# Transformer layer mixing gated delta and linear attention, with gated feed-forward

A Trainium2 kernel in Tile, and a series of changes to it. Each change is traced through the code, then its result is given.

The kernel projects normalised tokens, runs gated-delta and gated-linear-attention heads as Python generators, projects the mixed heads and adds the residual, and ends with a SiLU-gated feed-forward network and a final norm. Weights stream in as granules: a DMA into `raw`, a split into high and low float32r parts on the Activation and Vector engines, then units of matmuls into PSUM banks. `up_block` forms each block with seven products per pair of tiles, into four `d` banks for an even block and four `m` banks for an odd one, and evacuates them through closures in `late`. A modelled clock decides when a generator is stepped, and so the issue order on each engine; flags, `need` and `acquire` order the Python side, while data dependencies and tile slots order the engines. SBUF tiles for the split activations are recycled through the list `places`.

## The inputs

The reference program's inputs, by name, type and shape:

~~~text
x: float32 [1, 512, 2048]
meta_tokens: float32 [16, 2048]
attn_norm_w: float32 [1, 2048]
w_in: float32 [1, 2048, 7200]
gdn_conv_w: float32 [1, 4, 3072]
gdn_a_log: float32 [1, 8]
gdn_dt_bias: float32 [1, 8]
gdn_norm_w: float32 [1, 128]
gla_gate_w2: float32 [1, 16, 512]
gla_gate_b: float32 [1, 512]
gla_norm_w: float32 [1, 256]
w_out: float32 [1, 2048, 2048]
ffn_norm_w: float32 [1, 2048]
w_gate: float32 [1, 2048, 5632]
w_up: float32 [1, 2048, 5632]
w_down: float32 [1, 5632, 2048]
final_norm_w: float32 [2048]
~~~

## The kernel

This version passes the check below. Parts that the changes do not touch are left out, as marked.

~~~python
import math
from contextlib import ExitStack
import concourse.bass as bass
import concourse.tile as tile
from concourse import mybir
from concourse.masks import make_identity
from concourse._compat import with_exitstack
F32 = mybir.dt.float32
F32R = mybir.dt.float32r
I32 = mybir.dt.int32
AF = mybir.ActivationFunctionType
ALU = mybir.AluOpType
AX = mybir.AxisListType.X
PSUM = bass.MemoryType.PSUM
DRAM = bass.MemoryType.DRAM
P = 128
D = 2048
KT = D // P
NM = 16
T = 512
NT = T // P
L = NM + T
HL = L // 2
DFF = 5632
EPS = 1e-6
GH, DK = 8, 128
LH = 4
O_Q, O_K, O_V, O_Z, O_A = 0, 1024, 2048, 3072, 4096
O_LQ, O_LK, O_LV, O_LR, O_LO = 4112, 4624, 5136, 6160, 7184
NCH = 5
AR = 21
TB = 11
RAW = 2
WB = 3
DMA_NS = (500, 3500)
SEM_NS = 200
WARM = 9
ORDER = "q0 k0 a0 v0 q1 k1 v1 q2 k2 v2 q3 k3 v3 Q0 V0 V1 Q1 V2 V3 z0 z1 z2 z3 R0 R1 R2 R3"
ZC = 1
EAGER = 1
LATE = 3
SPARE = 2
LIM = 6500
SP_CONV = 2
SP_GLA = 2
SQ = 1
SG = 1
INV = 2
PTB = 8
UB = 3
N2S = 22
KBLK = (12, 12, 10, 6, 4)
CS = [NM] + [P] * 4
CO = [0] + [NM + P * i for i in range(4)]
class Clock:
    now = 0.0
    last = None
    dma = 0.0
    chain = 0.0
class Paced:
    def __init__(self, eng, clock, fixed, rate):
        self.eng, self.clock, self.fixed, self.rate = eng, clock, fixed, rate
        self.end = 0.0
    def __getattr__(self, name):
        f, ck = getattr(self.eng, name), self.clock
        def issue(*args, **kw):
            out = kw.get("out", args[0] if args else None)
            if name == "dma_start":
                ck.dma = max(ck.dma + DMA_NS[0], ck.chain + DMA_NS[1])
            elif self.rate is None:
                n = math.prod(out.shape[1:])
                cost = n / 2.4 * (1 if kw.get("rhs", out).dtype == F32R else 4) + 4
                ck.now += cost
                ck.chain = max(ck.chain, ck.now) + SEM_NS
            elif hasattr(out, "shape"):
                hop = SEM_NS - 60 if ck.last is not self else 0
                ck.last = self
                self.end = max(self.end, ck.now, ck.chain + hop) + self.fixed + math.prod(out.shape[1:]) / self.rate
                ck.chain = self.end + 60
            return f(*args, **kw)
        return issue
# ... lines 82 to 86 left out
):
    nc = tc.nc
    clock = Clock()
    V, A, G, PE, SP = (Paced(*a) for a in (
# ... lines 91 to 93 left out
    LN_EXP = "natural_log_exp_and_others"
    def pool(stack, name, **kw):
        return stack.enter_context(tc.tile_pool(name=name, bufs=kw.pop("bufs", 1), **kw))
# ... lines 97 to 106 left out
    def pd(name):
        return psD.tile([P, 512], F32, name=name, tag="d")
    def pm(name):
        return psM.tile([P, 512], F32, name=name, tag="m")
    live, promised = [0], [0]
    def ta(name, w=L):
        live[0] += 1
        return ar.tile([P, 536], F32, name=name, tag="a")[:, 0:w]
    def tb(name, dt=F32):
        return mx.tile([P, 2, P], dt, name=name, tag="b", bufs=TB)
    def two(ap):
        return ap.rearrange("p (h c) -> p h c", h=2)
    def flat(ap):
        return ap.rearrange("p a b -> p (a b)")
    tasks = []
    lim = [LIM]
    def tick():
        for t in list(tasks):
            if max(V.end, A.end) > clock.now + lim[0]:
                break
            if t[1] <= clock.now:
                step(t)
        clock.chain = clock.now
    def step(t):
        clock.chain = clock.now
        clock.dma = 0.0
        t[1] = math.inf
        try:
            t[1] = (next(t[0]) or 0) + max(clock.chain, clock.dma)
        except StopIteration:
            tasks.remove(t)
    def spawn(gen):
        tasks.append([gen, 0])
    def drain():
        while tasks:
            clock.now += 500
            tick()
    def need(ok):
        stop = clock.now + 1e6
        while not ok():
            assert clock.now < stop
            clock.now += 200
            tick()
    hooks = []
    flags = set()
    def until(f):
        while f not in flags:
            yield
    def free(n):
        live[0] -= n
    def room(n, spare):
        while live[0] + n > AR - spare:
            yield
    def room_now(n):
        promised[0] -= n
        need(lambda: live[0] + n <= AR)
    held = {}
    def acquire(tag, n=1):
        while held.get(tag, 0) >= n:
            yield
        held[tag] = held.get(tag, 0) + 1
    def release(tag):
        held[tag] -= 1
    granules = []
    state = {"dma": 0, "split": 0}
    def grow(i):
        while len(granules) <= i and jobs:
            next_job()
    def fetch(i, eng=A):
        grow(i)
        while state["dma"] <= min(i, len(granules) - 1):
            g = granules[state["dma"]]
            pl, tag, n = g.get("place", (None, "raw", RAW))
            g["raw"] = (pl or wp).tile([P, g["kk"], g["cols"]], F32, name="raw", tag=tag, bufs=n)
            for ap, c in g["loads"]:
                eng.dma_start(out=g["raw"][:, :, c:c + ap.shape[-1]], in_=ap)
            state["dma"] += 1
    def split(i):
        grow(i)
        while state["split"] <= min(i, len(granules) - 1):
# ... lines 187 to 194 left out
            h = wp.tile([P, g["kk"], g["cols"]], F32R, name="wh", tag="wh", bufs=WB)
            l = wp.tile([P, g["kk"], g["cols"]], F32R, name="wl", tag="wl", bufs=WB)
# ... lines 197 to 218 left out
    ident = const.tile([P, P], F32, name="ident")
    make_identity(nc, ident)
    onesR = const.tile([P, P], F32R, name="onesR")
    ones = onesR.bitcast(F32)
    one_c = const.tile([P, 1], F32, name="one_c")
    V.memset(one_c, 1.0)
    V.tensor_copy(out=onesR, in_=one_c.to_broadcast([P, P]))
    eps_c = const.tile([P, 1], F32, name="eps_c")
    V.memset(eps_c, EPS)
    eps_q = const.tile([P, 1], F32, name="eps_q")
    V.memset(eps_q, EPS * DK)
    colA = const.tile([P, P], F32, name="colA")
    colB = const.tile([P, 8], F32, name="colB")
    rowsA, rowsB = mx.tile([P, P], F32, name="rowsA"), tb("rowsB")
    rowsB = flat(rowsB)[:, 0:P]
    mt = [mx.tile([P, 4, 2, P], F32, name="nt", tag="nt", bufs=2).rearrange("p a b c -> p (a b c)") for _ in range(2)]
# ... lines 235 to 242 left out
    tri = mx.tile([P, P], F32, name="tri")
    suR = mx.tile([P, P], F32R, name="suR")
    su = suR.bitcast(F32)
    hi64 = mx.tile([P, 1], F32, name="hi64")
    rowm = mx.tile([P, NCH], F32, name="rowm")
    bd32 = mx.tile([P, P], F32, name="bd32")
    lm = {s: mx.tile([P, 64], F32, name=f"lm{s}") for s in (1, 2, 4, 8, 16, 32, 64)}
    alog_b = mx.tile([P, GH], F32, name="alog_b")
    dtb_b = mx.tile([P, GH], F32, name="dtb_b")
    z64 = mx.tile([P, 2, P], F32, name="z64")
    z128 = mx.tile([P, 2, P], F32, name="z128")
    idd = dram.tile([33, 32], F32, name="idd", tag="idd", bufs=1)
    ntms = [mx.tile([32, 2, 32], F32, name=f"ntm{i}") for i in range(2)]
    def t_consts():
# ... lines 257 to 267 left out
        def blocks(dst, step, w):
            n, m = dst.shape[1:]
            G.affine_select(out=dst, in_=ones[:, 0:n * m].rearrange("p (n m) -> p n m", m=m),
                            pattern=[[-step, n], [0, m]], compare_op=ALU.is_ge, fill=0.0, base=0, channel_multiplier=1)
            G.affine_select(out=dst, in_=dst, pattern=[[step, n], [0, m]], compare_op=ALU.is_ge, fill=0.0,
                            base=w - 1, channel_multiplier=-1)
# ... lines 274 to 290 left out
        flags.add("consts")
    def rstd_of(dst, ssq, n):
        A.activation(out=dst, in_=ssq, func=AF.Ln, bias=eps_c[0:ssq.shape[0]], scale=1.0 / n)
        A.activation(out=dst, in_=dst, func=AF.Exp, scale=-0.5)
    def row_bcast(*jobs):
        for _, cols, dg in jobs:
            n, t = cols.shape
            V.tensor_tensor(out=dg[0:n, 0:t * n].rearrange("p (t n) -> p t n", n=n),
                            in0=ident[0:n, None, 0:n].to_broadcast([n, t, n]),
                            in1=cols.unsqueeze(2).to_broadcast([n, t, n]), op=ALU.mult)
        yield
        for dst, cols, dg in jobs:
            n, t = cols.shape
            ps = pm("rb")
            mm(out=ps[:, 0:t * n], lhsT=ones[0:n, :], rhs=dg[0:n, 0:t * n], start=True, stop=True)
            V.tensor_copy(out=dst, in_=ps[:, 0:t * n])
    nA = [npA.tile([P, 8, L], F32R, name=f"nA{i}") for i in range(2)]
    nB = [npB.tile([P, 8, L], F32R, name=f"nB{i}") for i in range(2)]
    def nk(k):
        return [(nA if k < 8 else nB)[i][:, k % 8, :] for i in range(2)]
    R1 = const.tile([P, L], F32, name="R1")
    xv = x.rearrange("b (t p) d -> p (b t) d", p=P)
    ssq = const.tile([P, NT, 4], F32, name="ssq")
    ssm4 = const.tile([NM, 4], F32, name="ssm4")
    ssm = const.tile([NM, 1], F32, name="ssm")
    rs4 = const.tile([P, NT], F32, name="rs4")
    xq = [[ta(f"x{g}_{t}", 512) for t in range(NT)] for g in range(4)]
    def load_x(g):
        for t in range(NT):
            SP.dma_start(out=xq[g][t], in_=xv[:, t, 512 * g:512 * g + 512])
    def n_meta():
        mps = pm("mps")
        for k in range(KT):
            PE.transpose(out=mps[:, NM * k:NM * k + NM], in_=mt[k // 8][0:NM, P * (k % 8):P * (k % 8) + P],
                         identity=ident[0:NM, 0:NM])
        mtmp = flat(tb("mtmp")).rearrange("p (k c) -> p k c", c=NM)
        V.tensor_tensor(out=mtmp, in0=mps[:, 0:256].rearrange("p (k c) -> p k c", c=NM),
                        in1=aw.unsqueeze(2).to_broadcast([P, KT, NM]), op=ALU.mult)
        for i, n in enumerate((nA, nB)):
            A.copy(out=n[0][:, :, 0:NM], in_=mtmp[:, 8 * i:8 * i + 8, :])
            V.tensor_tensor(out=n[1][:, :, 0:NM], in0=mtmp[:, 8 * i:8 * i + 8, :],
                            in1=n[0][:, :, 0:NM].bitcast(F32), op=ALU.subtract)
    n_done = [0]
    def n_tile(k):
        ps = pm("xT")
        for t in range(NT):
            PE.transpose(out=ps[:, P * t:P * t + P], in_=xq[k // 4][t][:, P * (k % 4):P * (k % 4) + P],
                         identity=ident)
        h, l = nk(k)
        A.activation(out=h[:, NM:L], in_=ps, func=AF.Copy, scale=aw[:, k:k + 1])
        V.scalar_tensor_tensor(out=l[:, NM:L], in0=ps, scalar=aw[:, k:k + 1], in1=h[:, NM:L].bitcast(F32),
                               op0=ALU.mult, op1=ALU.subtract)
        n_done[0] = k + 1
    def junk():
        return mx.tile([P, L], F32, name="sg1", tag="sg1", bufs=SG)[:, 0:512]
    def x_sq(g, t):
        A.activation(out=junk(), in_=xq[g][t], func=AF.Square, accum_out=ssq[:, t, g:g + 1])
    def m_sq(g):
        A.activation(out=junk()[0:NM], in_=mt[g // 2][0:NM, 512 * (g % 2):512 * (g % 2) + 512], func=AF.Square,
                     accum_out=ssm4[:, g:g + 1])
    def t_norm():
        V.tensor_reduce(out=rs4, in_=ssq, axis=AX, op=ALU.add)
        V.tensor_reduce(out=ssm, in_=ssm4, axis=AX, op=ALU.add)
        rstd_of(rs4, rs4, D)
        rstd_of(ssm, ssm, D)
        yield
        yield from row_bcast((R1[:, 0:NM], ssm, mx.tile([P, L], F32, name="dg", tag="sg1", bufs=SG)),
                             (R1[:, NM:L], rs4, mx.tile([P, L], F32, name="dg", tag="sq", bufs=SQ)))
        flags.add("R1")
    w_in_v = w_in[0].rearrange("(k p) c -> p k c", p=P)
    def job(loads, evac, full=True, cols=256, mw=P, kk=4, after=None, mid=None, begin=None, hv=None):
        nct = max(1, cols // P)
        hv = hv or ([(0, HL), (HL, L)] if full else [(NM, L)])
# ... lines 364 to 387 left out
    def r1_evac(dst):
        def ev(ct, ps, a, b):
            V.tensor_tensor(out=dst[ct][:, a:b], in0=ps, in1=R1[0:ps.shape[0], a:b], op=ALU.mult)
        return ev
    tokc = mx.tile([P, NCH, 32], F32, name="tokc")
    gT = mx.tile([P, NCH, GH], F32, name="gT")
    gTH = mx.tile([P, NCH, GH], F32R, name="gTH")
    gTL = mx.tile([P, NCH, GH], F32R, name="gTL")
    bT = mx.tile([P, NCH, GH], F32, name="bT")
    t1 = mx.tile([P, NCH, GH], F32, name="t1")
    t2 = mx.tile([P, NCH, GH], F32, name="t2")
    nea = mx.tile([P, GH], F32, name="nea")
    exg = mx.tile([P, 3, NCH, GH], F32, name="exg")
    neg_egc = mx.tile([P, NCH, GH], F32, name="neg_egc")
    abT = mx.tile([64, L], F32, name="abT")
    def ab_job():
        hv = [(0, HL), (HL, L)]
        bank = []
        def split_ab(raw):
            w = wp.tile([P, 8, 64], F32R, name="wab", tag="wh", bufs=WB)
            A.copy(out=w[:, :, 0:32], in_=raw)
            V.tensor_tensor(out=w[:, :, 32:64], in0=raw, in1=w[:, :, 0:32].bitcast(F32), op=ALU.subtract)
            return (w,)
# ... lines 411 to 463 left out
    OM = [None] * 16
    mixd = dram.tile([KT, P, T], F32, name="mixd", tag="mixd", bufs=1)
    def sigmoid(dst, src):
        A.activation(out=dst, in_=src, func=AF.Exp, scale=-1.0)
        A.activation(out=dst, in_=dst, func=AF.Ln, bias=one_c)
        A.activation(out=dst, in_=dst, func=AF.Exp, scale=-1.0)
    def t_silu(t, w):
        yield from acquire("sg1", SG)
        sg = mx.tile([P, L], F32, name="sg1", tag="sg1", bufs=SG)[:, 0:w]
        sigmoid(sg, t)
        yield
        V.tensor_tensor(out=t, in0=t, in1=sg, op=ALU.mult)
        release("sg1")
    def squares(t, w):
        sH = mx.tile([P, L], F32R, name="sqH", tag="sqH", bufs=SQ)[:, 0:w]
        sL = mx.tile([P, L], F32R, name="sqL", tag="sqL", bufs=SQ)[:, 0:w]
        sq = mx.tile([P, L], F32, name="sq", tag="sq", bufs=SQ)[:, 0:w]
        A.activation(out=sq, in_=t, func=AF.Square)
        A.copy(out=sH, in_=sq)
        V.tensor_tensor(out=sL, in0=sq, in1=sH.bitcast(F32), op=ALU.subtract)
        return sq, (sH, sL)
    pres = {}
    def gdn_job(j, gi):
        def begin():
            room_now(2)
            pres[j, gi] = [ta("pre", L + 3) for _ in range(2)]
            for p_ in pres[j, gi]:
                G.memset(p_[:, 0:3], 0.0)
        def ev(ct, ps, a, b):
            V.tensor_tensor(out=pres[j, gi][ct][:, 3 + a:3 + b], in0=ps, in1=R1[:, a:b], op=ALU.mult)
        hv = ((NM - 4, 270), (270, L)) if gi == 0 else None
        job([((O_Q, O_K, O_V)[gi] + 256 * j, 256, 0)], ev, begin=begin, hv=hv,
            after=lambda: flags.add(("pre", j, gi)))
# ... lines 497 to 532 left out
    def blk(ap, odd):
        return ap.rearrange("p h (a b c) -> p h a b c", a=2, b=2)[:, :, :, odd, :]
    def t_pair(j):
# ... lines 536 to 545 left out
        dn = dram.tile([34, 32, 32], F32, name="dn", tag="dn")
        dy = dram.tile([34, 33, 32], F32, name="dy", tag="dy")
        yield from acquire("nt", 2)
        nt = mx.tile([P, 4, 2, P], F32, name="nt", tag="nt", bufs=2)
        ntm = ntms[j % 2]
        PTs = []
        def decays(c):
            n = CS[c]
            g2 = []
            for gx in (gTH, gTL):
                t = tb("g2", F32R)
                G.tensor_tensor(out=t[0:n, :, 0:n], in0=tri[0:n, None, 0:n].to_broadcast([n, 2, n]),
                                in1=gx[0:n, c, hs:hs + 2].bitcast(F32).unsqueeze(2).to_broadcast([n, 2, n]),
                                op=ALU.mult)
                g2.append(t)
            return g2
        g2 = decays(0)
        yield
        for c in range(NCH):
# ... lines 565 to 596 left out
            if c > 0:
                pt = mx.tile([P, 2, P], F32, name="pt", tag="pt", bufs=PTB)
# ... lines 599 to 611 left out
        bl = mx.tile([102, 32, 32], F32, name="bl", tag="bl")
        y = mx.tile([102, 11, 32], F32, name="y", tag="y")
        tmp = mx.tile([102, 128], F32, name="tmp", tag="tmp")
# ... lines 615 to 635 left out
        yc = mx.tile([P, 8, 32], F32, name="yc", tag="yc")
        xc = mx.tile([P, 8, 32], F32, name="xc", tag="xc")
        ym = mx.tile([32, 2, 32], F32, name="ym", tag="ym")
# ... lines 639 to 644 left out
        S = mx.tile([P, 2, P], F32, name="S", tag="S")
        ready = {}
        def prepare(c):
            n, o = CS[c], CO[c]
            if c > 0:
                i = c - 1
                yx = mx.tile([P, 2, 320], F32, name="yx", tag="yx", bufs=2)
# ... lines 652 to 731 left out
        def t_prepare():
            for h in range(2):
                yield from until(("conv", j, 2, h))
            for c in range(NCH):
                if c > 1:
                    yield from until(("scanned", j, c - 2))
                yield from prepare(c)
                yield
                if c == NCH - 1:
                    free(2)
                flags.add(("prepared", j, c))
# ... lines 743 to 776 left out
    def gate_job(base, j, **kw):
        def begin():
            room_now(2)
            zss[base, j] = [ta("zt", T) for _ in range(2)]
        def ev(ct, ps, a, b):
            V.tensor_tensor(out=zss[base, j][ct], in0=ps, in1=R1[:, a:b], op=ALU.mult)
        kw.setdefault("after", lambda: flags.add(("z", base, j)))
        job([((O_Z if base == 0 else O_LR) + 256 * j, 256, 0)], ev, full=False, begin=begin, **kw)
# ... lines 785 to 798 left out
    def gla_qk_job(j):
        def beginq():
            room_now(4)
            lqk[j] = [ta("lq", T) for _ in range(2)], [ta("lk") for _ in range(2)]
        def evq(ct, ps, a, b):
            V.scalar_tensor_tensor(out=lqk[j][0][ct], in0=ps, scalar=float(DK) ** -0.5, in1=R1[:, a:b],
                                   op0=ALU.mult, op1=ALU.mult)
        def evk(ct, ps, a, b):
            V.tensor_tensor(out=lqk[j][1][ct][:, a:b], in0=ps, in1=R1[:, a:b], op=ALU.mult)
        job([(O_LQ + 256 * j, 256, 0)], evq, full=False, begin=beginq)
        job([(O_LK + 256 * j, 256, 0)], evk, after=lambda: flags.add(("lk", j)))
    def gla_v_job(h):
        def begin():
            room_now(2)
            lvs[h] = [ta("lv") for _ in range(2)]
        def ev(ct, ps, a, b):
            V.tensor_tensor(out=lvs[h][ct][:, a:b], in0=ps, in1=R1[:, a:b], op=ALU.mult)
        job([(O_LV + 256 * h, 256, 0)], ev, begin=begin, after=lambda: flags.add(("lv", h)))
    def t_gla(h):
# ... lines 818 to 852 left out
        kst = mx.tile([P, 4, 2, P], F32, name="nt", tag="nt", bufs=2).rearrange("p a b c -> p (a b c)")
# ... lines 854 to 889 left out
        tot = mx.tile([P, 4], F32, name="tot", tag="tot", bufs=2)
# ... lines 891 to 904 left out
        def by_token(c):
            n, o = CS[c], CO[c]
            pt = pm("lT")
            for i, t in enumerate((k, v[0], v[1])):
                PE.transpose(out=pt[0:n, P * i:P * i + P], in_=t[:, o:o + n], identity=ident)
            kt, vf = flat(tb("lkt")), flat(tb("lvt"))
            A.copy(out=kt[0:n, 0:P], in_=pt[0:n, 0:P])
            A.copy(out=vf[0:n], in_=pt[0:n, P:3 * P])
            tok[c] = kt, vf
        S = flat(tb("lS"))
# ... lines 915 to 944 left out
    def mix_tile(k, pl, stage):
        h, l = (pl.tile([P, T], F32R, name=f"m{q}{k}") for q in "HL")
        SP.dma_start(out=stage, in_=mixd[k])
        def f():
            A.copy(out=h, in_=stage)
            V.tensor_tensor(out=l, in0=stage, in1=h.bitcast(F32), op=ALU.subtract)
            mH[k], mL[k] = h, l
        return f
    def mix_tiles(ks, pl, stage, done):
        pend = []
        ks = list(ks)
        while ks or pend:
            while ks and len(pend) < 3:
                k = ks.pop(0)
                pend.append((mix_tile(k, pl, stage()), clock.now + DMA_NS[1]))
                clock.dma = 0.0
            f, t = pend.pop(0)
            while clock.now < t:
                yield
            f()
            done()
            yield
    def low_done():
        sNA.close()
        mixA = hbox["mixA"] = pool(sMA, "mixA", side="right")
        def stage():
            return ta("mst", T)
        def t_mixA():
            yield from room(3, 0)
            yield from mix_tiles(range(8), mixA, stage, lambda: free(1))
        spawn(t_mixA())
    jobs = ORDER.split()
    tiles = dict(q=2, k=2, v=2, a=0, Q=4, V=2, z=2, R=2)
    def next_job():
        gates = [o for o in jobs if o[0] in "zR"]
        ready = [o for o in gates if (("scanned", int(o[1]), ZC) if o[0] == "z" else ("levels", int(o[1]))) in flags]
        others = [o for o in jobs if o[0] not in "zR"]
        if ready and len(ready) >= (EAGER if len(others) > LATE else 9):
            o = ready[0]
        elif others and (not ready or live[0] + promised[0] + tiles[others[0][0]] <= AR - SPARE):
            o = others[0]
        else:
# ... lines 987 to 990 left out
        if o[0] in "qkv":
            gdn_job(j, "qkv".index(o[0]))
        elif o[0] == "a":
            ab_job()
        elif o[0] == "Q":
            gla_qk_job(j)
        elif o[0] == "V":
            gla_v_job(j)
        else:
# ... lines 1000 to 1003 left out
    w_out_v = w_out[0].rearrange("(k p) c -> p k c", p=P)
    hbox = {}
    def tok_major(banks, wv, kbase, ktot, cb, pairs, done, new, used=lambda k: None):
        for g in range(ktot // 2):
            def unit(t, i, g=g):
                def f(wh, wl):
                    k = 2 * g + i
                    if k == 0:
                        banks[t] = new()
                    ts = slice(P * t, P * t + P)
                    need(lambda: pairs(k))
                    hi, lo = pairs(k)
                    for pi, (lhs, mov) in enumerate(((hi, wh), (lo, wh), (hi, wl))):
                        mm(out=banks[t], lhsT=lhs[:, ts], rhs=mov[:, i, :],
                           start=(k == 0 and pi == 0), stop=(k == ktot - 1 and pi == 2))
                    if t == NT - 1:
                        used(k)
                    if k == ktot - 1:
                        done(t, cb, banks[t])
                return f
            granules.append(dict(
                loads=[(wv[:, kbase + 2 * g:kbase + 2 * g + 2, 512 * cb:512 * cb + 512], 0)], kk=2, cols=512,
                units=[unit(t, i) for t in range(NT) for i in range(2)], after=None))
    places = []
    def place():
        pl, tag = places.pop(0)
        return pl.tile([P, T], F32R, name="pl", tag=tag), (pl, tag)
    def t_places(n):
        while len(places) < n:
            yield
    def wo_used(k):
        places.extend([(mix_pool(k), f"m{q}{k}") for q in "HL"])
    ssh = const.tile([P, NT, 4], F32, name="ssh")
    s1c = const.tile([P, NT], F32, name="s1c")
    r2c = const.tile([P, NT], F32, name="r2c")
    R2 = R1[:, 0:T]
    hd = dram.tile([P, NT, D], F32, name="hd", tag="hd", bufs=1)
    def junk2():
        return hbox["st"].tile([P, T], F32, name="jk", tag="jk", bufs=3)
    def wo_done(t, cb, ps):
        need(lambda: ("h", cb) in flags)
        hv = hbox["h"][cb][t]
        V.tensor_tensor(out=hv, in0=hv, in1=ps, op=ALU.add)
        A.activation(out=junk2(), in_=hv, func=AF.Square, accum_out=ssh[:, t, cb:cb + 1])
    def t_h(cb):
        h = hbox["h"][cb] = [hbox["hq"].tile([P, T], F32, name="h", tag=f"h{cb % 2}{t}") for t in range(NT)]
        for t in range(NT):
            A.dma_start(out=h[t], in_=xv[:, t, T * cb:T * cb + T])
            if t % 2:
                yield
        flags.add(("h", cb))
    B = [None] * (KT // 2)
    def t_scale():
        s = s1c
        rstd_of(s, ssh[:, :, 0], T)
        dg = hbox["dg"] = hbox["up"].tile([P, NT, P], F32, name="dgs", tag="dgs")
        V.tensor_tensor(out=dg, in0=ident[:, None, :].to_broadcast([P, NT, P]),
                        in1=s.unsqueeze(2).to_broadcast([P, NT, P]), op=ALU.mult)
        yield
    def norm_steps():
        V.tensor_reduce(out=r2c, in_=ssh, axis=AX, op=ALU.add)
        V.reciprocal(out=s1c, in_=s1c)
        rstd_of(r2c, r2c, D)
        yield
        dg = junk2()
        V.tensor_tensor(out=r2c, in0=r2c, in1=s1c, op=ALU.mult)
        V.tensor_tensor(out=dg.rearrange("p (t n) -> p t n", n=P), in0=ident[:, None, :].to_broadcast([P, NT, P]),
                        in1=r2c.unsqueeze(2).to_broadcast([P, NT, P]), op=ALU.mult)
        ps = pm("rb")
        mm(out=ps, lhsT=ones, rhs=dg, start=True, stop=True)
        yield
        V.tensor_copy(out=R2, in_=ps)
        flags.add("R2")
        yield
    def t_n2(cb):
        h = hbox["h"][cb]
        yield from acquire("n2")
        yield
        if cb == 0:
            yield from t_scale()
        for j in (2 * cb, 2 * cb + 1):
            bt = hbox["up"].tile([P, 4, 256], F32, name="bt", tag="t4", bufs=2)
            for i in range(2):
                k = 2 * j + i
                ps = pm("hT")
                c = 128 * (k % 4)
                for t in range(NT):
                    mm(out=ps[:, P * t:P * t + P], lhsT=h[t][:, c:c + P], rhs=hbox["dg"][:, t, :], start=True, stop=True)
                A.activation(out=bt[:, 2 * i:2 * i + 2, :], in_=ps, func=AF.Copy, scale=fw[:, k:k + 1])
            b12, b11, b22, b21 = (bt[:, i, :] for i in range(4))
            if j == KT // 2 - 2:
                norm = norm_steps()
                next(norm)
            elif j == KT // 2 - 1:
                next(norm)
                flags.add("hT")
            yield
            if j == KT // 2 - 1:
                next(norm)
            rt = hbox["up"].tile([P, 4, 256], F32, name="rt", tag="t4", bufs=2)
            q, r1, r2, r3 = (rt[:, i, :] for i in range(4))
            yield from t_places(7)
            pl = [place() for _ in range(7)]
            tiles_ = dict(zip(("b11", "b21", "b22", "q", "r1", "r2", "r3"), zip(pl, (b11, b21, b22, q, r1, r2, r3))))
            def high(*names):
                for n in names:
                    (p_, _), src = tiles_[n]
                    A.copy(out=p_[:, 0:256], in_=src)
            def low(*names):
                for n in names:
                    (p_, _), src = tiles_[n]
                    V.tensor_tensor(out=p_[:, 256:512], in0=src, in1=p_[:, 0:256].bitcast(F32), op=ALU.subtract)
            high("b11", "b21", "b22")
            V.tensor_tensor(out=r1, in0=b11, in1=b12, op=ALU.subtract)
            V.scalar_tensor_tensor(out=r3, in0=b22, scalar=-1.0, in1=b12, op0=ALU.mult, op1=ALU.subtract)
            V.tensor_tensor(out=r2, in0=b22, in1=r1, op=ALU.subtract)
            high("r1", "r3", "r2")
            low("b11")
            V.tensor_tensor(out=q, in0=b21, in1=r2, op=ALU.subtract)
            high("q")
            low("b21", "b22", "r1", "r3", "r2", "q")
            clock.chain = max(V.end, A.end)
            yield
            B[j] = pl
        for t in range(NT):
            SP.dma_start(out=hd[:, t, T * cb:T * cb + T], in_=h[t])
        if cb >= 2:
            places.extend((hbox["hq"], f"h{cb % 2}{t}") for t in range(NT))
        release("n2")
        if cb < 2:
            yield from t_h(cb + 2)
    for cb in range(4):
        tok_major({}, w_out_v, 0, KT, cb, lambda k: mH[k] and (mH[k], mL[k]), wo_done, lambda: pd("wo"),
                  wo_used if cb == 3 else lambda k: None)
    n_wo = len(granules)
    w_gate_v = w_gate[0].rearrange("(k p) c -> p k c", p=P)
    w_up_v = w_up[0].rearrange("(k p) c -> p k c", p=P)
    w_dn_v = w_down[0].rearrange("(k p) c -> p k c", p=P)
    KD = DFF // P
    NU = DFF // 128
    actd = dram.tile([KD, P, T], F32, name="actd", tag="actd", bufs=1)
    late = []
    def between():
        clock.chain = clock.now
        if late:
            late.pop(0)()
            clock.chain = clock.now
    def last_split():
        f = hbox.pop("split", None)
        if f:
            f()
    def split_up(raw):
        r = raw.rearrange("p (j q) (m c) -> p j (q m) c", q=2, m=2)
        a21, a11, a22, a12 = (r[:, :, i, :] for i in range(4))
        up = hbox["up"]
        ah = up.tile([P, 2, 3, P], F32R, name="ah", tag="ah", bufs=UB)
        al = up.tile([P, 2, 3, P], F32R, name="al", tag="al", bufs=UB)
        sh = wp.tile([P, 2, 4, P], F32R, name="sh", tag="wh", bufs=WB)
        sl = wp.tile([P, 2, 4, P], F32R, name="sl", tag="wl", bufs=WB)
        s = up.tile([P, 2, 4, P], F32, name="us", tag="us", bufs=2)
        A.copy(out=ah, in_=r[:, :, 1:4, :])
        clock.chain = clock.now
        V.tensor_tensor(out=s[:, :, 0:2, :], in0=r[:, :, 1:3, :], in1=r[:, :, 0:1, :].to_broadcast([P, 2, 2, P]),
                        op=ALU.subtract)
        between()
        last_split()
        between()
        V.tensor_tensor(out=s[:, :, 2, :], in0=s[:, :, 1, :], in1=a11, op=ALU.add)
        between()
        V.tensor_tensor(out=s[:, :, 3, :], in0=a12, in1=s[:, :, 2, :], op=ALU.subtract)
        clock.chain = clock.now
        A.copy(out=sh, in_=s)
        clock.chain = clock.now
        def low():
            V.tensor_tensor(out=al, in0=r[:, :, 1:4, :], in1=ah.bitcast(F32), op=ALU.subtract)
            clock.chain = clock.now
            V.tensor_tensor(out=sl, in0=s, in1=sh.bitcast(F32), op=ALU.subtract)
        hbox["split"] = low
        return [[(ah[:, j, i, :], al[:, j, i, :]) for i in range(3)]
                + [(sh[:, j, i, :], sl[:, j, i, :]) for i in range(4)] for j in range(2)],
    PRODUCTS = (((5, 5), (2, 1)), ((3, 6), (4, 4)), ((1, 3), (6, 2)), ((0, 0),))
    sgs = {}
    def up_block(n):
        banks = []
        wv, c0 = (w_gate_v, w_up_v)[n % 2], 256 * (n // 2)
        def evac():
            def two_(ps):
                return ps.rearrange("p (a b) -> p a b", a=2)
            if n % 2 == 0:
                need(lambda: "R2" in flags)
                sgs[0] = hbox["up"].tile([P, 4, 256], F32, name="sg", tag="t4", bufs=2)
            cu = sgs[0] if n % 2 == 0 else hbox["up"].tile([P, 4, 256], F32, name="up", tag="t4", bufs=2)
            p1 = hbox["up"].tile([P, 1, 256], F32, name="p1", tag="p1")
            ba, bb, bc, bd = banks
            A.copy(out=p1[:, 0, :], in_=bd[:, 0:256])
            yield
            V.tensor_tensor(out=cu[:, 0:4:3, :], in0=p1.to_broadcast([P, 2, 256]), in1=two_(ba), op=ALU.add)
            yield
            V.tensor_tensor(out=cu[:, 1:3, :], in0=cu[:, 0:1, :].to_broadcast([P, 2, 256]), in1=two_(bb), op=ALU.add)
            yield
            V.tensor_tensor(out=cu[:, 0, :], in0=cu[:, 1, :], in1=bb[:, 256:512], op=ALU.add)
# ... lines 1205 to 1207 left out
            if n % 2 == 0:
                V.tensor_tensor(out=cu, in0=cu, in1=R2.unsqueeze(1).to_broadcast([P, 2, T]), op=ALU.mult)
                A.activation(out=cu, in_=cu, func=AF.Silu)
                if n == NU - 2:
                    A.preload_act_table_set(LN_EXP)
            else:
                V.tensor_tensor(out=cu, in0=cu, in1=sgs[0].rearrange("p (m h) c -> p m (h c)", m=2), op=ALU.mult)
                SP.dma_start(out=actd[n - 1:n + 1].rearrange("k p t -> p k t"), in_=cu)
            yield
        def at_end():
            steps = evac()
            late.extend([lambda: next(steps)] * 5)
        for g in range(4):
            def unit(i, b, g=g):
                def f(w):
                    j = 2 * g + i
                    if j == 0:
                        if n == 1 and b == 0:
                            need(lambda: "hT" in flags)
                        banks.append((pd if n % 2 == 0 else pm)("ub"))
                    need(lambda: B[j])
                    for half, (wi, bi) in enumerate(PRODUCTS[b]):
                        (wh, wl), x_ = w[i][wi], B[j][bi][0]
                        out = banks[b][:, 256 * half:256 * half + 256]
                        for pi, (lhs, mov) in enumerate(((wh, x_[:, 0:256]), (wh, x_[:, 256:512]), (wl, x_[:, 0:256]))):
                            mm(out=out, lhsT=lhs, rhs=mov, start=(j == 0 and half == 0 and pi == 0),
                               stop=(j == KT // 2 - 1 and half == len(PRODUCTS[b]) - 1 and pi == 2))
                    if n == NU - 1 and b == 3:
                        places.extend(p_ for _, p_ in B[j])
                return f
            granules.append(dict(
                loads=[(wv[:, 4 * g:4 * g + 4, c0:c0 + 256], 0)], kk=4, cols=256, split=split_up,
                units=[unit(i, b) for i in range(2) for b in range(4)],
                after=at_end if g == 3 else None))
# ... lines 1242 to 1247 left out
    ssf = const.tile([P, NT, 4], F32, name="ssf")
    rf = const.tile([P, NT], F32, name="rf")
# ... lines 1250 to 1252 left out
    def dn_done(t, cb, ps):
        need(lambda: ("hf", cb) in flags)
        hv = hbox["hf"][:, t, 512 * cb:512 * cb + 512]
        V.scalar_tensor_tensor(out=hv, in0=ps, scalar=r2c[:, t:t + 1], in1=hv, op0=ALU.mult, op1=ALU.add)
    def dn_last(t, cb, ps):
        h, fwb = hbox["hf"], hbox["fwb"]
        dn_done(t, cb, ps)
        hv = h[:, t, 512 * cb:512 * cb + 512]
        A.activation(out=junk2(), in_=hv, func=AF.Square, accum_out=ssf[:, t, cb:cb + 1])
        r = rf[:, t:t + 1]
        if cb == 3:
            V.tensor_reduce(out=r, in_=ssf[:, t, :], axis=AX, op=ALU.add)
            rstd_of(r, r, D)
        V.tensor_tensor(out=hv, in0=hv, in1=fwb[:, 512 * cb:512 * cb + 512], op=ALU.mult)
        if cb == 3:
            for c, eng in ((0, V), (1, A), (2, V), (3, A)):
                hv = h[:, t, 512 * c:512 * c + 512]
                if eng is V:
                    V.tensor_scalar(out=hv, in0=hv, scalar1=r, scalar2=None, op0=ALU.mult)
                else:
                    A.activation(out=hv, in_=hv, func=AF.Copy, scale=r)
                SP.dma_start(out=ov[:, t, 512 * c:512 * c + 512], in_=hv)
    def t_stream(what):
        pend = []
        what = list(what)
        def load(eng):
            src, dst, key = what.pop(0)
            raw = junk2()
            eng.dma_start(out=raw, in_=src)
            pend.append((raw, dst, key, clock.now + DMA_NS[1]))
            clock.dma = 0.0
        for _ in range(3):
            load(SP)
        yield from until("up")
        while what or pend:
            while what and len(pend) < 3:
                load(A)
            raw, dst, key, t = pend.pop(0)
            while clock.now < t:
                yield
            yield from t_places(2)
            (h, ph), (l, pl) = place(), place()
            A.copy(out=h, in_=raw)
            V.tensor_tensor(out=l, in0=raw, in1=h.bitcast(F32), op=ALU.subtract)
            dst[key] = h, l, ph, pl
            yield
    kb = [sum(KBLK[:i]) for i in range(len(KBLK) + 1)]
    LK = kb[-2]
    for k0, k1 in zip(kb[:-2], kb[1:-1]):
        def used(k, k0=k0):
            places.extend(acts[k0 + k][2:])
        for cb in range(4):
            tok_major({}, w_dn_v, k0, k1 - k0, cb, lambda k, k0=k0: (k0 + k in acts) and acts[k0 + k][0:2], dn_done,
                      lambda: pd("dwn"), used if cb == 3 else lambda k: None)
    def run_last():
        for t in range(NT):
            ts = slice(P * t, P * t + P)
            for cb in range(4):
# ... lines 1311 to 1320 left out
    with tc.manual_schedule():
        load_x(0)
        fetch(0, SP)
        load_x(1)
        fetch(1, SP)
        load_x(2)
        load_x(3)
        warm = pm("warm")
        ones_w = mx.tile([P, L], F32R, name="ones_w", tag="sqH", bufs=SQ)[:, 0:512]
        V.tensor_copy(out=ones_w, in_=one_c.to_broadcast([P, 512]))
        for _ in range(WARM):
            mm(out=warm, lhsT=onesR, rhs=ones_w, start=True, stop=True)
        clock.now = clock.chain = 0.0
        cps = pm("cps")
        PE.transpose(out=cps[:, 0:P], in_=rowsA, identity=ident)
        V.tensor_copy(out=colA, in_=cps[:, 0:P])
        for k in range(2):
            n_tile(k)
        split(0)
        n_meta()
        for k in range(2, 4):
            n_tile(k)
        squares_left = [lambda g=g, t=t: x_sq(g, t) for g in range(4) for t in range(NT)]
        squares_left[8:8] = [lambda g=g: m_sq(g) for g in range(4)]
        for k in range(4, KT):
            hooks.append(lambda k=k: n_tile(k))
            hooks.append(lambda n=2 if k < 12 else 1: [squares_left.pop(0)() for _ in range(n) if squares_left])
        def start():
            while squares_left:
                squares_left.pop(0)()
            free(16)
            for t in [t_norm(), t_consts()] + [t_pair(j) for j in range(4)]:
                spawn(t)
            tick()
# ... lines 1355 to 1367 left out
        n2p = pool(sH, "n2p")
        hbox["st"] = pool(sH, "st")
        mixB = pool(sH, "mixB")
        hbox["hq"] = pool(sH, "hq")
        sU = ExitStack()
        hbox["up"] = pool(sU, "up")
        hbox["h"] = {}
        for g in up_granules[2::3]:
            g["place"] = (hbox["up"], "raw", 1)
        places.extend((n2p, f"n{i}") for i in range(N2S))
        def t_mixB():
            yield from mix_tiles(range(8, KT), mixB, junk2, lambda: None)
            yield from t_h(0)
            yield 5000
            yield from t_h(1)
        mix_pool = lambda k: hbox["mixA"] if k < 8 else mixB
        spawn(t_mixB())
        for cb in range(4):
# ... lines 1386 to 1390 left out
                       + [(w_dn_v[:, k, 512 * cb:512 * cb + 512], lw, (k, cb)) for cb in range(4) for k in range(LK, KD)]))
        tick()
        run_granules(n_in + n_up - 4, n_in + n_up - 2)
        flags.add("up")
        run_granules(n_in + n_up - 2, n_in + n_up)
        while late:
            late.pop(0)()
        sU.close()
        lim[0] = LIM
        dp = pool(sH, "dp")
        h = hbox["hf"] = dp.tile([P, NT, D], F32, name="hf")
        fwb = hbox["fwb"] = dp.tile([P, D], F32, name="fwb")
        def load_h(cb, eng):
            for t in range(NT):
                eng.dma_start(out=h[:, t, 512 * cb:512 * cb + 512], in_=hd[:, t, 512 * cb:512 * cb + 512])
            flags.add(("hf", cb))
        def t_hf():
            load_h(0, SP)
            while len(acts) < KBLK[0]:
                yield
            for cb in range(1, 4):
                load_h(cb, A)
                yield 5000
            A.dma_start(out=fwb, in_=final_w.partition_broadcast(P))
        spawn(t_hf())
        run_granules(n_in + n_up, len(granules))
        drain()
        run_last()
        sH.close()
        sMA.close()
_INS = ['x', 'meta_tokens', 'attn_norm_w', 'w_in', 'gdn_conv_w', 'gdn_a_log', 'gdn_dt_bias', 'gdn_norm_w',
        'gla_gate_w2', 'gla_gate_b', 'gla_norm_w', 'w_out', 'ffn_norm_w', 'w_gate', 'w_up', 'w_down',
        'final_norm_w']
_OUTS = [((1, T, D), 'float32')]
def kernel(**inputs):
# ... lines 1426 to 1432 left out
    for name in _INS:
        a = _np.ascontiguousarray(inputs[name])
        arrays[f"in_{name}_dram"] = a
        args.append(nc.dram_tensor(f"in_{name}_dram", a.shape, _mybir.dt.from_np(a.dtype), kind="ExternalInput").ap())
    for i, (shape, dtype) in enumerate(_OUTS):
        dt = _mybir.dt.from_np(_np.dtype(dtype))
        args.append(nc.dram_tensor(f"out_{i}_dram", shape, dt, kind="ExternalOutput").ap())
# ... lines 1440 to 1445 left out
~~~

## The check

Each version is built for the chip and then run in the instruction-level simulator with its race detector on. The run must end, and the outputs must be finite and agree with the reference within bounds. A version can fail by a data race (a PSUM bank conflict among them), a semaphore race, a deadlock, NaN or inf, wrong values, a read of memory that it has not written, or a refusal by the build. The simulator fills memory that was never written with NaN and refuses most reads of bytes that still belong to an earlier tile. Tile gives a tile its slot at its first write; tiles of one tag take their slots in the order in which the code first writes them, while other ready work may be reordered; a deadlock over slots is found when the kernel is built.

## Change 1, to the kernel above

~~~diff
--- before.py
+++ after.py
@@ -48,7 +48,7 @@
 INV = 2
 PTB = 8
 UB = 3
-N2S = 22
+N2S = 21
 KBLK = (12, 12, 10, 6, 4)
 CS = [NM] + [P] * 4
 CO = [0] + [NM + P * i for i in range(4)]
@@ -1162,23 +1162,17 @@
         sl = wp.tile([P, 2, 4, P], F32R, name="sl", tag="wl", bufs=WB)
         s = up.tile([P, 2, 4, P], F32, name="us", tag="us", bufs=2)
         A.copy(out=ah, in_=r[:, :, 1:4, :])
-        clock.chain = clock.now
         V.tensor_tensor(out=s[:, :, 0:2, :], in0=r[:, :, 1:3, :], in1=r[:, :, 0:1, :].to_broadcast([P, 2, 2, P]),
                         op=ALU.subtract)
         between()
-        last_split()
-        between()
+        V.tensor_tensor(out=al, in0=r[:, :, 1:4, :], in1=ah.bitcast(F32), op=ALU.subtract)
         V.tensor_tensor(out=s[:, :, 2, :], in0=s[:, :, 1, :], in1=a11, op=ALU.add)
         between()
+        last_split()
         V.tensor_tensor(out=s[:, :, 3, :], in0=a12, in1=s[:, :, 2, :], op=ALU.subtract)
-        clock.chain = clock.now
+        between()
         A.copy(out=sh, in_=s)
-        clock.chain = clock.now
-        def low():
-            V.tensor_tensor(out=al, in0=r[:, :, 1:4, :], in1=ah.bitcast(F32), op=ALU.subtract)
-            clock.chain = clock.now
-            V.tensor_tensor(out=sl, in0=s, in1=sh.bitcast(F32), op=ALU.subtract)
-        hbox["split"] = low
+        hbox["split"] = lambda: V.tensor_tensor(out=sl, in0=s, in1=sh.bitcast(F32), op=ALU.subtract)
         return [[(ah[:, j, i, :], al[:, j, i, :]) for i in range(3)]
                 + [(sh[:, j, i, :], sl[:, j, i, :]) for i in range(4)] for j in range(2)],
     PRODUCTS = (((5, 5), (2, 1)), ((3, 6), (4, 4)), ((1, 3), (6, 2)), ((0, 0),))
~~~

This change has `split_up` issue the subtraction into `al` within its own call, leaves only the `sl` subtraction to `last_split`, regroups the `between` calls and sets `N2S` to 21. Two things are to be checked: whether each `al` gets its slot without waiting on work queued behind it on the Vector engine, and whether every `sl` is written before the matmuls of its granule read it.

`al` has `bufs=UB`, three slots, so the `al` of granule i takes the slot of granule i−3 and waits for that granule's matmuls. Those read `sl` of i−3, which `last_split` issues inside `split_up` of i−2, two calls ahead on the Vector queue. They also need PSUM banks. `at_end` queues five evacuation steps and each split has three `between()` calls, so where `late` was empty before, two splits issue all five, while a block has four granules. The `rb` bank is read by `next(norm)` in the step of `t_n2` right after its matmul, ahead of the 18 operations that build `B[7]`. Every wait of `al` points backwards.

At the top `al` and `sl` are both first written in `last_split`, so a granule's units already stand behind that call. The new closure runs in the same call, and only `between` steps and split operations lie between its old and new position, no unit. `us` has two slots, and `s` of i−1 has its last read in `split_up` of i, ahead of `s` of i+1. `sl` therefore precedes its readers. `N2S = 21` leaves 21 + 32 + 4 = 57 entries for 8 × 7 = 56.

Verdict: it passes the check.

Result: the version passed the check.

## Change 2, to the kernel above

~~~diff
--- before.py
+++ after.py
@@ -48,7 +48,7 @@
 INV = 2
 PTB = 8
 UB = 3
-N2S = 22
+N2S = 21
 KBLK = (12, 12, 10, 6, 4)
 CS = [NM] + [P] * 4
 CO = [0] + [NM + P * i for i in range(4)]
@@ -1400,16 +1400,14 @@
         dp = pool(sH, "dp")
         h = hbox["hf"] = dp.tile([P, NT, D], F32, name="hf")
         fwb = hbox["fwb"] = dp.tile([P, D], F32, name="fwb")
-        def load_h(cb, eng):
-            for t in range(NT):
-                eng.dma_start(out=h[:, t, 512 * cb:512 * cb + 512], in_=hd[:, t, 512 * cb:512 * cb + 512])
-            flags.add(("hf", cb))
         def t_hf():
-            load_h(0, SP)
             while len(acts) < KBLK[0]:
                 yield
-            for cb in range(1, 4):
-                load_h(cb, A)
+            for cb in range(4):
+                for t in range(NT):
+                    A.dma_start(out=h[:, t, 512 * cb:512 * cb + 512], in_=hd[:, t, 512 * cb:512 * cb + 512])
+                    yield
+                flags.add(("hf", cb))
                 yield 5000
             A.dma_start(out=fwb, in_=final_w.partition_broadcast(P))
         spawn(t_hf())
~~~

This change moves the first reload of `hd` into `hf` from the SP queue to the Activation queue, after twelve `acts` exist, yields after each load and sets `N2S` to 21. Two things are to be checked: whether `("hf", cb)` is flagged only after all four loads that `dn_done` relies on are issued, and whether the `fwb` load is issued before `dn_last` reads it.

The inner loop issues `A.dma_start` for `t` 0 to 3, each followed by `yield`, and `flags.add(("hf", cb))` stands after the loop. `dn_done` begins with `need(lambda: ("hf", cb) in flags)` and only then issues its Vector operation. In block 0 it is called at k = 11, after `need(lambda: pairs(k))` has held for twelve `acts`, so `while len(acts) < KBLK[0]` no longer holds `t_hf`. The four rounds take about 4 × (4 × 3500 + 5000) = 76,000 ns of the 1e6 that `need` allows. All four loads thus precede their reader. The `hd` stores are on SP; the Trainium skill's page on DMA says that a shared queue does not order a DMA behind an earlier DMA's write and that the completion wait does, so the Activation queue loses nothing.

The `fwb` load is the last statement of `t_hf`. The printed `tok_major` calls take `wo_done` or `dn_done`; `dn_last` is left to `run_last()`. Before that call stands `drain()`, whose `while tasks:` ends only when `t_hf` has ended, so the load is issued first. With 21 + 32 + 4 = 57 entries, `places` covers the 56 of `B`.

Verdict: it passes the check.

Result: the version passed the check.

## Change 3, to the kernel above

~~~diff
--- before.py
+++ after.py
@@ -48,7 +48,7 @@
 INV = 2
 PTB = 8
 UB = 3
-N2S = 22
+N2S = 21
 KBLK = (12, 12, 10, 6, 4)
 CS = [NM] + [P] * 4
 CO = [0] + [NM + P * i for i in range(4)]
~~~

This change lowers `N2S` from 22 to 21, so `places` starts with one `n2p` entry fewer. Two things are to be checked: whether `places` still yields seven entries for every `B[j]` that `t_n2` builds, up to the last, and whether `t_stream` still obtains the pairs that each block of `KBLK` and `run_last` hold at once.

Before `B[7]` is built, `places` receives 21 entries of `n2p`, two from each of 16 `wo_used` calls, and four `hq` tags that `t_n2(2)` adds ahead of `release("n2")`: 21 + 32 + 4 = 57 against 8 × 7 = 56. `B[0]` to `B[2]` use the 21. `B[3]` brings the sum to 28, so it waits for four `wo_used` calls. The last output block makes them at k = 0 to 3, whereas its first `wo_done`, which needs `("h", 3)` and so `t_n2(1)`, comes at k = 15. `B[6]` ends at 49 of 53, and `B[7]` has the `hq` tags because `t_n2(3)` acquires `"n2"` after that release. Each `B[j]` gets seven.

Five entries remain after `t_n2(3)` adds four more, and the last block's `b == 3` units return 56: 61 entries, 30 pairs. `KBLK` asks for at most 12 pairs at once, and `used` returns them at `cb == 3`. `run_last` holds 4 `acts` and 4 × 4 weight pairs, 20 pairs. `t_stream` serves its list in order, so later pairs never overtake those a block awaits. Both demands are met.

Verdict: it passes the check.

Result: the version passed the check.

## Change 4, on top of change 2

~~~diff
--- before.py
+++ after.py
@@ -1060,21 +1060,14 @@
         V.tensor_tensor(out=dg, in0=ident[:, None, :].to_broadcast([P, NT, P]),
                         in1=s.unsqueeze(2).to_broadcast([P, NT, P]), op=ALU.mult)
         yield
-    def norm_steps():
+    def t_r2():
         V.tensor_reduce(out=r2c, in_=ssh, axis=AX, op=ALU.add)
+        rstd_of(r2c, r2c, D)
         V.reciprocal(out=s1c, in_=s1c)
-        rstd_of(r2c, r2c, D)
-        yield
-        dg = junk2()
         V.tensor_tensor(out=r2c, in0=r2c, in1=s1c, op=ALU.mult)
-        V.tensor_tensor(out=dg.rearrange("p (t n) -> p t n", n=P), in0=ident[:, None, :].to_broadcast([P, NT, P]),
-                        in1=r2c.unsqueeze(2).to_broadcast([P, NT, P]), op=ALU.mult)
-        ps = pm("rb")
-        mm(out=ps, lhsT=ones, rhs=dg, start=True, stop=True)
-        yield
-        V.tensor_copy(out=R2, in_=ps)
+        yield
+        yield from row_bcast((R2, r2c, junk2()))
         flags.add("R2")
-        yield
     def t_n2(cb):
         h = hbox["h"][cb]
         yield from acquire("n2")
@@ -1091,15 +1084,9 @@
                     mm(out=ps[:, P * t:P * t + P], lhsT=h[t][:, c:c + P], rhs=hbox["dg"][:, t, :], start=True, stop=True)
                 A.activation(out=bt[:, 2 * i:2 * i + 2, :], in_=ps, func=AF.Copy, scale=fw[:, k:k + 1])
             b12, b11, b22, b21 = (bt[:, i, :] for i in range(4))
-            if j == KT // 2 - 2:
-                norm = norm_steps()
-                next(norm)
-            elif j == KT // 2 - 1:
-                next(norm)
+            yield
+            if j == KT // 2 - 1:
                 flags.add("hT")
-            yield
-            if j == KT // 2 - 1:
-                next(norm)
             rt = hbox["up"].tile([P, 4, 256], F32, name="rt", tag="t4", bufs=2)
             q, r1, r2, r3 = (rt[:, i, :] for i in range(4))
             yield from t_places(7)
@@ -1132,6 +1119,8 @@
         release("n2")
         if cb < 2:
             yield from t_h(cb + 2)
+        if cb == 3:
+            yield from t_r2()
     for cb in range(4):
         tok_major({}, w_out_v, 0, KT, cb, lambda k: mH[k] and (mH[k], mL[k]), wo_done, lambda: pd("wo"),
                   wo_used if cb == 3 else lambda k: None)
~~~

This change replaces `norm_steps`, interleaved with the last two column groups of `t_n2`, by `t_r2`, which runs after `t_n2(3)` has stored its tiles and uses `row_bcast`. Two things are to be checked: whether the `rb` bank gets a slot of tag `m` without waiting on banks of `up_block(1)`, and whether `R2` is written before the evacuation of `up_block(0)` reads it.

`t_r2` starts after `B[j] = pl` and four `hd` stores, which put its next step at least 3500 ns on; `row_bcast` then yields again before `pm("rb")`. Block 1 is held by `need(lambda: "hT" in flags)`, a line with a purpose only if block 1 opens before `B[7]` exists. `"hT"` is flagged before `B[7]` is built. The fourth `ub` bank opens after 18 matmuls of 256 / 2.4 + 4 = 111 ns, about 2 µs. Two blocks in flight use four `d` and four `m` of eight PSUM banks, so all four `m` slots are taken when the `rb` matmul reaches the PE.

A slot comes free when block 1's evacuation reads its bank. That evacuation multiplies by `sgs[0]`, so its steps stand in `late` behind block 0's, whose first step is `need(lambda: "R2" in flags)`.

The flag follows `V.tensor_copy(out=dst, ...)`, so `R2` is ordered ahead of block 0's multiplication, and this closes the circle: `rb` waits for a bank of block 1, that bank for evacuation steps queued behind the `R2` copy, and the copy for the `rb` matmul.

Verdict: it deadlocks.

Result: the version deadlocked.

~~~text
DeadlockException: Deadlock detected!
Tile rb_11189 (needed by I-11190, InstMatmult from kernel.py::80) is waiting for a slot of tag 'm' of pool 'psM' (bufs=4); all of that tag's slots are held by ub_10937, ub_10956, ub_10963, ub_10970.
If the tiles on a line above must be live at the same time, raise bufs= for their tag or give some of them another tag.
  line 1427, in kernel: with _tile.TileContext(nc) as tc:
~~~
